# A change to a kernel

A Trainium2 kernel in raw Bass. Each change is traced through the code before it is run; then its result is given, and at the end why.

## The inputs

From the reference program:

~~~python
D_MODEL = 1024
BATCH = 1
SEQ = 256
DEPTH = 1
CHUNK = 64
N_META = 16
Q_BLOCK = 128
HEAD_DIM = 64
N_HEADS_FOX = 8
N_HEADS_SB = 8
WIDTH_FOX = N_HEADS_FOX * HEAD_DIM
WIDTH_SB = N_HEADS_SB * HEAD_DIM
D_FF = 2816
CONV_WIDTH = 3
EPS = 1e-6
SPLIT_SIZES = (WIDTH_FOX, WIDTH_FOX, WIDTH_FOX, N_HEADS_FOX,
               WIDTH_SB, WIDTH_SB, WIDTH_SB, D_MODEL, D_MODEL)
PROJ_WIDTH = sum(SPLIT_SIZES)
SPLIT_POINTS = tuple(sum(SPLIT_SIZES[:i + 1]) for i in range(len(SPLIT_SIZES) - 1))
PLE_DIM = 256
N_DIFF_HEADS = 8
DIFF_HEAD_DIM = 64
DIFF_V_DIM = 2 * DIFF_HEAD_DIM
N_RET_HEADS = 4
RET_KEY_DIM = 128
RET_VAL_DIM = 2 * RET_KEY_DIM
D_FF_2 = 4 * D_MODEL
RET_CHUNK = 128
DIFF_QK_W = N_DIFF_HEADS * 2 * DIFF_HEAD_DIM
DIFF_V_W = N_DIFF_HEADS * DIFF_V_DIM
RET_QK_W = N_RET_HEADS * RET_KEY_DIM
RET_V_W = N_RET_HEADS * RET_VAL_DIM
D_IN = sum(IN_SPLITS)
_drawn_inputs = setup_inputs
def setup_inputs(seed=0):
    out = dict(first_inputs(seed))
    for name, value in second_inputs(seed + 1).items():
        if name != "x":
            out[name + "_2"] = value
    return out
def setup_inputs(seed=0):
    import zlib
    import numpy as np
    out = dict(_drawn_inputs(seed))
    spreads = {}
    factors = {'conv_b': 3.039,
     'g_mix_2': 5.298,
     'lam_q1_2': 200.0,
     'lam_k1_2': 5.993,
     'lam_q2_2': 40.84,
     'lam_k2_2': 23.877,
     'g_diff_sub_2': 190.3,
     'g_ret_sub_2': 37.996,
     'g_mlp_2': 13.837,
     'g_ple_2': 200.0,
     'w_ple_gate_2': 31.568,
     'p_2': 8.0,
     'w_ple_2': 8.0}
    for name, (base, spread) in spreads.items():
        noise = np.random.default_rng([zlib.crc32(name.encode()), seed]).standard_normal(out[name].shape)
        drawn = base * np.exp(spread * noise) if base else spread * noise
        out[name] = __import__('jax').numpy.asarray(drawn.astype(out[name].dtype))
    for name, factor in factors.items():
        out[name] = (out[name] * factor).astype(out[name].dtype)
    return out
~~~

## The kernel

This version passes the check below. Parts that the changes do not touch are left out, as marked.

~~~python
from contextlib import ExitStack
import numpy as np
import concourse.bass as bass
from concourse import mybir
P = 128
F32 = mybir.dt.float32
F32R = mybir.dt.float32r
ALU = mybir.AluOpType
ACT = mybir.ActivationFunctionType
AX = mybir.AxisListType
EXP_SET = "natural_log_exp_and_others"
SIG_SET = "sigmoid_and_others"
GELU_SET = "gelu_apprx_tanh_and_others"
NM = 16
L = 272
T0 = 14
LQ = L - T0
S = 256
KT = 8
# ... lines 20 to 25 left out
NRAW, NHL = 4, 4
# ... lines 27 to 60 left out
C_MMASK = C_DECAY + 4 * 384
C_SEL = C_MMASK + 128
NCST = C_SEL + 8
# ... lines 64 to 69 left out
def program(nc, wts, xT, cst, fcst, lamv, pT, out):
    ctx = ExitStack()
    with ctx:
        def sb(name, shape, dt=F32):
            return ctx.enter_context(nc.sbuf_tensor(name, shape, dt))
        def sem(name):
            return ctx.enter_context(nc.semaphore(name))
        raw = sb("raw", [P, NRAW, 1024])
        wh = sb("wh", [P, NHL, 1024], F32R)
        wl = sb("wl", [P, NHL, 1024], F32R)
        hT = sb("hT", [P, KT, L])
        xnh = sb("xnh", [P, KT, L], F32R)
        xnl = sb("xnl", [P, KT, L], F32R)
        a1h = sb("a1h", [P, KT, LQ], F32R)
        a1l = sb("a1l", [P, KT, LQ], F32R)
        a2h = sb("a2h", [P, KT, S], F32R)
        a2l = sb("a2l", [P, KT, S], F32R)
        qk = sb("qk", [P, 16, L])
        va = sb("va", [P, 12, 512])
        gt = sb("gt", [P, 16, LQ])
        gr = sb("gr", [P, KT, S])
        work = sb("work", [P, 8, 418])
        tmpb = sb("tmpb", [P, 6, L])
        rb = sb("rb", [P, 2, L])
        small = sb("small", [P, 64])
        smallh = sb("smallh", [P, 2, 64])
# ... lines 96 to 103 stand in the diff
        ident = csb[:, C_IDENT:C_IDENT + 128]
        ones = onesb[:, :]
        negu = csb[:, C_NEGU:C_NEGU + 128]
        negone = csb[:, C_NEG1:C_NEG1 + 128]
        fmask = csb[:, C_FMASK:C_FMASK + 416]
        dist = csb[:, C_DIST:C_DIST + 384]
        decay = csb[:, C_DECAY:C_DECAY + 4 * 384].rearrange("p (h n) -> p h n", h=4)
# ... lines 111 to 117 stand in the diff
        s_init, s_pad = sem("s_init"), sem("s_pad")
        s_hi, s_hid, s_lo, s_blk = sem("s_hi"), sem("s_hid"), sem("s_lo"), sem("s_blk")
        s_sqa, s_sqd, s_sq, s_sqp = sem("s_sqa"), sem("s_sqd"), sem("s_sq"), sem("s_sqp")
        s_sum, s_ln, s_rs = sem("s_sum"), sem("s_ln"), sem("s_rs")
        s_nt, s_xhi, s_xlo = sem("s_nt"), sem("s_xhi"), sem("s_xlo")
        s_meta = sem("s_meta")
        s_va, s_evA, s_evD = sem("s_va"), sem("s_evA"), sem("s_evD")
        s_fa, s_fd, s_selr = sem("s_fa"), sem("s_fd"), sem("s_selr")
        s_mq, s_mb, s_mtr, s_md, s_me = sem("s_mq"), sem("s_mb"), sem("s_mtr"), sem("s_md"), sem("s_me")
        s_z, s_ab, s_ex, s_lg, s_sp, s_mk = (sem(f"s_{n}") for n in ("z", "ab", "ex", "lg", "sp", "mk"))
        s_cum, s_e, s_emk, s_av, s_ohi, s_olo = (sem(f"s_{n}") for n in ("cum", "e", "emk", "av", "ohi", "olo"))
        s_fs, s_fb, s_fm, s_fe, s_fn = (sem(f"s_{n}") for n in ("fs", "fb", "fm", "fe", "fn"))
        s_ft, s_fx1, s_fx0 = sem("s_ft"), sem("s_fx1"), sem("s_fx0")
        s_gs = sem("s_gs")
        s_m1, s_m3, s_m3d = sem("s_m1"), sem("s_m3"), sem("s_m3d")
        s_mt, s_an, s_hp, s_hd = sem("s_mt"), sem("s_an"), sem("s_hp"), sem("s_hd")
        s_cv, s_ca, s_cb, s_gl, s_gv = (sem(f"s_{n}") for n in ("cv", "ca", "cb", "gl", "gv"))
        s_zh, s_zl, s_down = sem("s_zh"), sem("s_zl"), sem("s_down")
        s_lmd, s_lma = sem("s_lmd"), sem("s_lma")
        s_ds, s_db, s_dm, s_de, s_dn, s_dt, s_dc = (sem(f"s_{n}") for n in ("ds", "db", "dm", "de", "dn", "dt", "dc"))
        s_do, s_dx, s_dsq, s_dss, s_dv, s_dl = (sem(f"s_{n}") for n in ("do", "dx", "dsq", "dss", "dv", "dl"))
        s_dp, s_dr, s_dw, s_dh, s_ya = (sem(f"s_{n}") for n in ("dp", "dr", "dw", "dh", "ya"))
        s_rz, s_rp, s_ro, s_ry, s_rq, s_rss, s_rln, s_rrs, s_rn = (
            sem(f"s_{n}") for n in ("rz", "rp", "ro", "ry", "rq", "rss", "rln", "rrs", "rn"))
        s_pt = sem("s_pt")
        s_sg, s_sm, s_sh, s_yr = sem("s_sg"), sem("s_sm"), sem("s_sh"), sem("s_yr")
        s_x2, s_ph, s_pl, s_pp, s_rl, s_zq, s_x3 = (sem(f"s_{n}") for n in ("x2", "ph", "pl", "pp", "rl", "zq", "x3"))
        s_gg, s_gm, s_xf, s_fin = sem("s_gg"), sem("s_gm"), sem("s_xf"), sem("s_fin")
        def ev1(t):
            c = EV1[t]
            return (s_evA if c == "A" else s_evD), EV1[:t + 1].count(c)
# ... lines 149 to 152 left out
        xk = lambda k: hT[:, k, NM:L]
        pp = lambda k: qk[:, 8 + k, 0:S]
        QR = lambda h: va[:, 8 + h // 2, (h % 2) * 256:(h % 2) * 256 + 256]
        KR = lambda h: va[:, 10 + h // 2, (h % 2) * 256:(h % 2) * 256 + 256]
        B_S, B_T, B_O = (3, 4), (5, 6), 7
        B_Z = lambda h: 3 + h % 4
        SB_A = lambda h: work[:, 2 * (h % 4), 0:418]
        SB_E = lambda h: work[:, 2 * (h % 4) + 1, 0:418]
# ... lines 161 to 163 left out
        def tensor_engine(e):
            def mm(o, lhsT, rhs, start, stop):
                return e.matmul(o, lhsT, rhs, start=start, stop=stop, skip_group_check=True)
# ... lines 167 to 169 left out
            def tile(i, o, xh, xl, ks, kx=None, mid=None):
                e.wait_ge(s_lo, i + 1)
                s = i % NHL
                for n, k in enumerate(ks):
# ... lines 174 to 200 left out
            def values(i0, banks, starts, inst, meta=None, pump=None, m0=0):
                for q in range(4):
                    s = (i0 + q) % NHL
                    e.wait_ge(s_lo, i0 + q + 1)
                    for kk in range(2):
# ... lines 206 to 214 left out
                        if meta is not None:
                            e.wait_ge(s_meta, 4 * k + 2 + (2 if m0 == 0 else 0))
                            mm(bank[meta][:, :], a1h[:, k, m0:m0 + 128], mh, k == 0, False)
                            t = mm(bank[meta][:, :], a1h[:, k, m0:m0 + 128], ml, False, k == KT - 1)
                        if kk:
                            t.then_inc(s_blk, 1)
                        if pump:
                            pump(2 * q + kk)
            XH = lambda n0, n1: (lambda k: xnh[:, k, n0:n1])
            XL = lambda n0, n1: (lambda k: xnl[:, k, n0:n1])
            e.wait_ge(s_init, 1)
            warm(9, 6)
            for k in range(1, KT, 2):
                e.wait_ge(s_sq, (k + 1) // 2)
                t = mm(bank[7][:, 0:L], ones, qk[:, k, :], k == 1, k == KT - 1)
            t.then_inc(s_sum, 1)
# ... lines 231 to 251 stand in the diff
                mm(z[:, 0:418], negu, a, False, False)
# ... lines 253 to 269 stand in the diff
                if pair:
                    e.wait_ge(s_olo, pair)
                for c, (q0, a, b) in enumerate(SB_CK):
                    for h in (2 * pair, 2 * pair + 1):
                        lo = 64 * (h % 2)
                        t = mm(o[lo:lo + 64, q0:LQ], va[:, c, h * 64:h * 64 + 64], SB_E(h)[:, a:b], c == 0, c == 2)
                        if c == 2:
                            t.then_inc(s_av, 1)
            def meta_scores():
                e.wait_ge(*ev1(16))
                e.wait_ge(s_evA, EV1[:17].count("A"))
                e.wait_ge(s_e, 8)
                for h in range(8):
                    par, pair = h % 2, h // 2
                    o = bank[B_S[par]][0:2, pair * NM:(pair + 1) * NM]
                    t = mm(o, qk[64 * par:64 * par + 64, 8 + pair, 0:2], qk[64 * par:64 * par + 64, 12 + pair, 0:NM],
# ... lines 286 to 299 stand in the diff
                e.wait_ge(s_md, 7)
# ... lines 301 to 327 stand in the diff
                e.wait_ge(s_fn, 3 * h + 3)
                if h < 2:
                    e.wait_ge(s_md, 8)
                else:
                    e.wait_ge(s_fx1, h - 1)
                e.transpose(tb[:, 0:128], px[:, NM:144], ident)
                e.transpose(tb[:, 128:256], px[:, 144 + NM:144 + 144], ident)
# ... lines 335 to 356 stand in the diff
                elif p == META_AT + 1:
# ... lines 358 to 373 stand in the diff
                    e.wait_ge(s_va, 2)
                elif t == 1:
                    e.wait_ge(s_va, 3)
                elif t == 2:
                    e.wait_ge(s_va, 4)
                elif t == 3:
                    e.wait_ge(s_fa, 1)
                    e.wait_ge(s_fd, 1)
                else:
                    e.wait_ge(*ev1(t - 3))
                tile(B_F + t, bank[t % 3][:, 0:L - n0], XH(n0, L), XL(n0, L), range(KT),
                     mid=lambda: pump1(2 * t)).then_inc(s_blk, 1)
                pump1(2 * t + 1)
            A1H, A1L = (lambda k: a1h[:, k, :]), (lambda k: a1l[:, k, :])
            for m in range(8):
                ba, bb = (2 * m + 1) % 8, (2 * m) % 8
                if m == 0:
                    e.wait_ge(s_olo, 4)
                    e.wait_ge(*ev1(30))
                    e.wait_ge(*ev1(31))
                elif m == 1:
                    e.wait_ge(*ev1(32))
                    e.wait_ge(s_fx0, 8)
                elif m == 2:
                    e.wait_ge(s_fx1, 7)
                elif m == 3:
                    e.wait_ge(s_fx1, 8)
# ... lines 401 to 403 left out
                if m == 0:
                    e.wait_ge(s_olo, 8)
# ... lines 406 to 655 left out
        def scalar_engine(e):
            made = {"n": 0}
            def hi_to(n):
                for i in range(made["n"], min(n, N_BLOCKS)):
                    if i % 8 != 7:
# ... lines 661 to 663 left out
                        e.activation(wh[:, i % NHL, :], raw[:, i % NRAW, :], ACT.Copy).then_inc(s_hi, 1)
                made["n"] = max(made["n"], n)
            def root(n, b, cols, width):
                r = rb[:, n % 2, 0:cols]
                e.wait_ge(s_sum, n + 1)
                e.activation(r, b, ACT.Ln, bias=eps, scale=1.0 / width).then_inc(s_ln, 1)
                e.wait_ge(s_ln, n + 1)
                e.activation(r, r, ACT.Exp, scale=-0.5).then_inc(s_rs, 1)
            def halves_hi(inst, n, between=None):
                for k in range(KT + 1):
                    if between and k in between:
                        hi_to(between[k])
                    if k < KT:
                        e.wait_ge(s_nt, 8 * inst_nt(inst) + k + 1)
                        e.activation(xnh[:, k, 0:n], tmpb[:, k % 6, 0:n], ACT.Copy).then_inc(s_xhi, 1)
            e.preload_act_table_set(EXP_SET)
            for k in range(0, KT, 2):
                e.wait_ge(s_x[k // 4], 16)
                e.activation(qk[:, k, :], hT[:, k, :], ACT.Square).then_inc(s_sqa, 1)
            hi_to(1)
            e.wait_ge(s_col, 16)
            root(0, bank[7][:, 0:L], L, 1024)
            halves_hi(0, L, {2: 2, 5: 3})
# ... lines 687 to 693 stand in the diff
                e.activation(w0, bank[0][0:8, 0:L], ACT.Abs, bias=b8).then_inc(s_fa, 1)
                e.wait_ge(s_fa, 1)
                e.activation(w0, w0, ACT.Exp, scale=-1.0).then_inc(s_fa, 1)
                e.wait_ge(s_fa, 2)
                e.activation(w0, w0, ACT.Ln, bias=1.0).then_inc(s_fa, 1)
            def sb_softplus(h):
                a = SB_A(h)
                e.wait_ge(s_z, h + 1)
                if h >= 4:
                    e.wait_ge(s_cum, h - 3)
                e.activation(a, bank[B_Z(h)][:, 0:418], ACT.Abs).then_inc(s_ab, 1)
                e.wait_ge(s_ab, h + 1)
                e.activation(a, a, ACT.Exp, scale=-1.0).then_inc(s_ex, 1)
            def sb_log(h):
                a = SB_A(h)
                e.wait_ge(s_ex, h + 1)
                e.activation(a, a, ACT.Ln, bias=1.0).then_inc(s_lg, 1)
            def sb_exp(h):
                e.wait_ge(s_cum, h + 1)
                if h in (1, 3):
                    e.wait_ge(s_fd, 2)
                if h >= 4:
                    e.wait_ge(s_av, h - 3)
                e.activation(SB_E(h), bank[B_Z(h)][:, 0:418], ACT.Exp).then_inc(s_e, 1)
            def heads_hi(n, j):
                e.wait_ge(s_av, 2 * n + 2)
                e.activation(a1h[:, j, :], bank[B_O][:, 0:LQ], ACT.Copy).then_inc(s_ohi, 1)
            def meta_exp():
                w = work[0:2, 3, 0:128]
                e.wait_ge(s_md, 4)
                e.activation(w, w, ACT.Exp).then_inc(s_me, 1)
            def fox_exp(h):
                par = h % 2
                px = work[:, 4 * par, :]
                nb, sm = (small[:, 32 + 8 * par + 2 * i:34 + 8 * par + 2 * i] for i in (1, 2))
                e.wait_ge(s_fm, 3 * h + 3)
                for c, (a, b) in enumerate(CK):
                    e.activation(px[:, a:b], px[:, a:b], ACT.Exp, bias=nb[:, c:c + 1],
                                 accum_out=sm[:, c:c + 1]).then_inc(s_fe, 1)
            def fox_copy(h):
                par = h % 2
                e.wait_ge(s_ft, 2 * h + 1)
                if h >= 2:
                    e.wait_ge(s_av, 8 + h - 1)
                e.activation(work[:, 4 * par + 2, 0:384], bank[B_T[par]][:, 0:384], ACT.Copy).then_inc(s_fx1, 1)
            def sigmoids(ms, w):
                for m in ms:
                    e.wait_ge(*ev1(17 + m))
# ... lines 742 to 768 left out
            for t in range(33):
# ... lines 770 to 775 left out
                elif EV1[t] == "A":
                    e.wait_ge(s_blk, B_F + t + 1)
                    if t < 17:
                        e.activation(qk[:, (0 if t < 9 else 8) + m, 0:LQ], o[:, 0:LQ], ACT.Copy, scale=0.125).then_inc(s_evA, 1)
                    else:
                        e.activation(gt[:, t - 17, :], o[:, 0:LQ],
                                     ACT.Copy if t - 17 < RAW_GATES else ACT.Sigmoid).then_inc(s_evA, 1)
                pump1(2 * t + 1)
            sigmoids(range(2 * (66 - SIG_AT), RAW_GATES), LQ)
            def mix_hi(inst, m, n):
# ... lines 786 to 789 left out
                e.activation(xnh[:, m, 0:n], tmpb[:, 2 * m % 6, 0:n], ACT.Copy).then_inc(s_xhi, 1)
# ... lines 791 to 809 left out
            def square_sum(n, n0, n1):
                for k in range(KT):
# ... lines 812 to 815 left out
                    e.activation(qk[:, 8 + k, 0:n1 - n0], hT[:, k, n0:n1], ACT.Square).then_inc(s_sqa, 1)
# ... lines 817 to 821 left out
            def z_hi(n, zi, src, done, freed):
                e.wait_ge(done, n if done is s_gv else n - FF1)
                if freed is not None:
                    e.wait_ge(s_blk, freed + 1)
                e.activation(a2h[:, zi, :], src, ACT.Copy).then_inc(s_zh, 1)
            hi_to(B_FF + 5)
            for j in range(FF1 + LAG1):
                if j < FF1:
                    for half in range(2):
# ... lines 831 to 838 left out
                        e.activation(tmpb[:, slot, 0:S], bank[(2 * j + half) % 4][:, 2:2 + S], ACT.Identity,
                                     bias=ccol[:, c + 3:c + 4], scale=ccol[:, c + 2:c + 3]).then_inc(s_cv, 1)
# ... lines 841 to 862 left out
            for j in range(2):
                e.wait_ge(s_lmd, j + 1)
                e.activation(small[:, 51 + j:52 + j], small[:, 49 + j:50 + j], ACT.Exp).then_inc(s_lma, 1)
            def diff_slope(h):
                e.wait_ge(s_cst, 16)
                if h >= 2:
                    e.wait_ge(s_dm, 5 * (h - 2) + 4)
                e.activation(work[:, 4 * (h % 2) + 2, 0:384], dist, ACT.Copy, scale=2.0 ** (-(h + 1))).then_inc(s_db, 1)
# ... lines 871 to 879 left out
            def diff_copy(h):
# ... lines 881 to 883 left out
                e.activation(work[:, 4 * (h % 2) + 3, 0:384], bank[B_T2][:, 0:384], ACT.Copy).then_inc(s_dc, 1)
            def diff_square(h):
                e.wait_ge(s_dx, h + 1)
                e.activation(qk[:, 8 + h, 0:S], qk[:, h, 0:S], ACT.Square, scale=2.0 ** -10).then_inc(s_dsq, 1)
            def diff_logs(h):
                v1, v2 = tmpb[:, h % 6, 0:S], qk[:, 8 + h, 0:S]
                e.wait_ge(s_dv, 2 * h + 1)
                e.activation(v1, v1, ACT.Ln, bias=eps, scale=2.0 ** 13).then_inc(s_dl, 1)
                e.wait_ge(s_dv, 2 * h + 2)
                e.activation(v2, v2, ACT.Ln, scale=2.0 ** -50).then_inc(s_dl, 1)
# ... lines 894 to 904 left out
            def ret_root(h):
# ... lines 906 to 909 left out
                e.activation(r, bank[B_T2][:, 0:S], ACT.Ln, bias=eps, scale=1.0 / 256).then_inc(s_rln, 1)
                e.wait_ge(s_rln, h + 1)
                e.activation(r, r, ACT.Exp, scale=-0.5).then_inc(s_rrs, 1)
            def silu_sigmoid(m):
# ... lines 914 to 916 left out
                e.activation(tmpb[:, m % 6, 0:S], gr[:, m, :], ACT.Sigmoid).then_inc(s_sg, 1)
            def silu_hi(m):
                e.wait_ge(s_sm, 2 * m + 2)
                e.activation(a2h[:, m, :], tmpb[:, m % 6, 0:S], ACT.Copy).then_inc(s_sh, 1)
# ... lines 921 to 952 left out
            def proj2(t, i, p):
# ... lines 954 to 956 left out
                if EV2[t] == "A":
                    e.wait_ge(s_blk, i + 1)
                    if t < 16:
                        e.activation(qk[:, t // 2, 0:S], o, ACT.Copy, scale=0.125).then_inc(s_evA, 1)
                    elif t < 20:
                        e.activation(QR(t - 16), o, ACT.Copy).then_inc(s_evA, 1)
                    elif t < 24:
                        e.activation(KR(t - 20), o, ACT.Copy, scale=128 ** -0.5).then_inc(s_evA, 1)
                    elif t < 36:
                        e.activation(gr[:, t - 28, :], o, ACT.Copy).then_inc(s_evA, 1)
# ... lines 967 to 985 left out
            for k in range(2):
                e.activation(a1h[:, k, 0:S], qk[:, k, 0:S], ACT.Copy).then_inc(s_ph, 1)
# ... lines 988 to 998 left out
            def ple_copy(m, b):
# ... lines 1000 to 1003 left out
                e.activation(pp(m), bank[b][:, 0:S], ACT.Copy).then_inc(s_pp, 1)
# ... lines 1005 to 1010 left out
            for j in range(FF2 + LAG2):
                if j < FF2:
# ... lines 1013 to 1017 left out
                    e.activation(tmpb[:, j % 6, 0:S], bank[j % 4][:, 0:S], ACT.Relu).then_inc(s_rl, 1)
# ... lines 1019 to 1034 left out
            for m in range(8):
# ... lines 1036 to 1040 left out
                e.activation(tmpb[:, m % 6, 0:S], bank[GB[m % 7]][:, 0:S], ACT.Sigmoid).then_inc(s_gg, 1)
# ... lines 1042 to 1048 left out
        def vector_engine(e):
            made = {"n": 0}
            def lo_to(n):
                for i in range(made["n"], min(n, N_BLOCKS)):
                    hi, lo, src = wh[:, i % NHL, :], wl[:, i % NHL, :], raw[:, i % NRAW, :]
                    if i % 8 == 7:
                        e.wait_ge(s_raw[i % NRAW], 16 * (i // NRAW + 1))
                        e.wait_ge(s_blk, i - NHL + 1)
                        e.tensor_copy(hi, src).then_inc(s_hid, 1)
# ... lines 1058 to 1060 left out
                    e.tensor_tensor(lo, src, hi.bitcast(F32), ALU.subtract).then_inc(s_lo, 1)
                made["n"] = max(made["n"], n)
            def low(lo, src, hi):
                return e.tensor_tensor(lo, src, hi.bitcast(F32), ALU.subtract)
            def normalise(inst, n, src, gcol, r, root, ready=None, between=None):
                for k in range(KT + 1):
                    if between and k in between:
                        lo_to(between[k])
                    if k < KT:
# ... lines 1070 to 1075 left out
                        e.scalar_tensor_tensor(tmpb[:, k % 6, 0:n], src(k), ccol[:, gcol + k:gcol + k + 1], r,
                                               ALU.mult, ALU.mult).then_inc(s_nt, 1)
                    if k:
                        j = k - 1
                        e.wait_ge(s_xhi, 8 * inst + j + 1)
                        low(xnl[:, j, 0:n], tmpb[:, j % 6, 0:n], xnh[:, j, 0:n]).then_inc(s_xlo, 1)
            e.memset(ones, 1.0).then_inc(s_init, 1)
            e.memset(a1h[:, :, 0:128].bitcast(F32), 0.0).then_inc(s_init, 1)
            for k in range(1, KT, 2):
                e.wait_ge(s_x[k // 4], 16)
                e.tensor_tensor(qk[:, k, :], hT[:, k, :], hT[:, k, :], ALU.mult).then_inc(s_sqd, 1)
                e.wait_ge(s_sqd, (k + 1) // 2)
                e.wait_ge(s_sqa, (k + 1) // 2)
                e.tensor_tensor(qk[:, k, :], qk[:, k, :], qk[:, k - 1, :], ALU.add).then_inc(s_sq, 1)
            lo_to(1)
            e.wait_ge(s_col, 16)
            normalise(0, L, lambda k: hT[:, k, :], COL_G0, rb[:, 0, 0:L], 1, between={2: 2, 5: 3})
            def values_out(i0, n, dst, meta, banks):
                e.wait_ge(s_blk, i0 + 4)
                d, o = dst(0)[0:NM, :], bank[meta]
                e.wait_ge(s_pad, 3)
                e.tensor_copy(d, o[64:64 + NM, :]).then_inc(s_va, 1)
                e.wait_ge(s_va, n + 1)
                e.tensor_tensor(d, d, o[0:NM, :], ALU.add).then_inc(s_va, 1)
                for c, b in enumerate(banks):
                    e.tensor_copy(dst(1 + c), bank[b][:, :]).then_inc(s_va, 1)
            for q in range(4):
                lo_to(B_VB + q + 4)
            values_out(B_VB, 0, lambda c: va[:, (2, 0, 1)[c], :], 0, (1, 2))
            for q in range(4):
                lo_to(B_VA + q + 4)
            values_out(B_VA, 4, lambda c: va[:, 3 + c, :], 3, (4, 5))
            def forget():
                w0, w1 = work[0:8, 3, 0:L], work[0:8, 7, 0:L]
                e.wait_ge(s_blk, B_F + 1)
                e.wait_ge(s_fa, 1)
# ... lines 1112 to 1130 stand in the diff
                e.scalar_tensor_tensor(a, bank[B_Z(h)][:, 0:418], 0.0, a, ALU.max, ALU.add).then_inc(s_sp, 1)
            def heads_lo(n, j):
                e.wait_ge(s_ohi, n + 1)
                low(a1l[:, j, :], bank[B_O][:, 0:LQ], a1h[:, j, :]).then_inc(s_olo, 1)
            def meta_softmax():
                w = work[0:2, 3, 0:128]
                w3 = w.rearrange("p (h k) -> p h k", k=NM)
                mx, sm = small[0:2, 0:8], small[0:2, 8:16]
                bc = lambda a: a.unsqueeze(2).to_broadcast([2, 8, NM])
                e.wait_ge(s_mb, 1)
                for par in range(2):
                    dst = w.rearrange("p (q c k) -> p q c k", c=2, k=NM)[:, :, par, :]
                    src = bank[B_S[par]][0:2, 0:64].rearrange("p (q k) -> p q k", k=NM)
                    msk = mmask[0:2, 0:64].rearrange("p (q k) -> p q k", k=NM)
                    e.tensor_tensor(dst, src, msk, ALU.add).then_inc(s_md, 1)
                e.wait_ge(s_md, 2)
                e.tensor_reduce(mx, w3, AX.X, ALU.max).then_inc(s_md, 1)
                e.wait_ge(s_md, 3)
                e.tensor_tensor(w3, w3, bc(mx), ALU.subtract).then_inc(s_md, 1)
                e.wait_ge(s_me, 1)
                e.tensor_reduce(sm, w3, AX.X, ALU.add).then_inc(s_md, 1)
# ... lines 1152 to 1154 left out
                e.tensor_tensor(w3, w3, bc(sm), ALU.mult).then_inc(s_md, 1)
            def meta_copy():
                e.wait_ge(s_mtr, 1)
                e.tensor_copy(small[0:NM, 16:32], bank[B_T[0]][0:NM, 0:16]).then_inc(s_md, 1)
            def fox_max(h):
                par = h % 2
                s, px = bank[B_S[par]], work[:, 4 * par, :]
                mx, nb = (small[:, 32 + 8 * par + 2 * i:34 + 8 * par + 2 * i] for i in range(2))
                e.wait_ge(s_fb, h + 1)
                if h >= 2:
                    e.wait_ge(s_ft, 2 * (h - 2) + 2)
                for c, (a, b) in enumerate(CK):
                    e.tensor_tensor_reduce(px[:, a:b], s[:, a:b], fmask[:, a:b], 1.0, NEG, ALU.add, ALU.max,
                                           mx[:, c:c + 1]).then_inc(s_fm, 1)
                e.wait_ge(s_fm, 3 * h + 2)
                e.tensor_scalar(nb, mx, -1.0, None, ALU.mult).then_inc(s_fm, 1)
            def fox_scale(h):
                par = h % 2
                px, sm = work[:, 4 * par, :], small[:, 32 + 8 * par + 4:34 + 8 * par + 4]
                e.wait_ge(s_fe, 2 * h + 2)
                e.reciprocal(sm, sm).then_inc(s_fn, 1)
                e.wait_ge(s_fn, 3 * h + 1)
                for c, (a, b) in enumerate(CK):
                    e.tensor_scalar(px[:, a:b], px[:, a:b], sm[:, c:c + 1], None, ALU.mult).then_inc(s_fn, 1)
            def fox_copy(h):
                par = h % 2
                e.wait_ge(s_ft, 2 * h + 2)
                if h >= 2:
                    e.wait_ge(s_av, 8 + h - 1)
                e.tensor_copy(work[0:NM, 4 * par + 3, 0:256], bank[B_S[par]][0:NM, 0:256]).then_inc(s_fx0, 1)
# ... lines 1185 to 1205 left out
            for t in range(33):
# ... lines 1207 to 1212 left out
                elif EV1[t] == "D":
                    e.wait_ge(s_blk, B_F + t + 1)
                    if t < 17:
                        k = kb[:, m, 0:L] if t < 9 else qk[:, 12 + m, 0:L]
                        e.tensor_copy(k, o[:, 0:L]).then_inc(s_evD, 1)
# ... lines 1218 to 1220 left out
            def gate_ready(m):
                for g in (m, 8 + m):
                    if g < RAW_GATES:
                        e.wait_ge(s_gs, g + 1)
                    else:
                        e.wait_ge(*ev1(17 + g))
            def mix(inst, m, n, oa, ob):
# ... lines 1228 to 1231 left out
                e.tensor_tensor(x1, oa, gt[:, m, 0:n], ALU.mult).then_inc(s_m1, 1)
                e.tensor_tensor(x2, ob, gt[:, 8 + m, 0:n], ALU.mult).then_inc(s_m1, 1)
                if m == 7:
                    e.wait_ge(s_m1, base + 16)
                    e.tensor_tensor(x1, x1, x2, ALU.add).then_inc(s_m3d, 1)
            def mix_lo(inst, m, n):
                e.wait_ge(s_xhi, 8 * inst + m + 1)
                low(xnl[:, m, 0:n], tmpb[:, 2 * m % 6, 0:n], xnh[:, m, 0:n]).then_inc(s_xlo, 1)
# ... lines 1240 to 1253 left out
            def add_normed(n, src, gcol, r, root, n0, n1):
                for k in range(KT):
# ... lines 1256 to 1260 left out
                    e.scalar_tensor_tensor(x, src(k), ccol[:, gcol + k:gcol + k + 1], r, ALU.mult, ALU.mult).then_inc(s_an, 1)
                    if k % 2:
                        e.wait_ge(s_an, 8 * n + k + 1)
                        e.tensor_tensor(hT[:, k, n0:n1], hT[:, k, n0:n1], x, ALU.add).then_inc(s_hd, 1)
# ... lines 1265 to 1268 left out
            def z_lo(n, zi, src):
                e.wait_ge(s_zh, n)
                low(a2l[:, zi, :], src, a2h[:, zi, :]).then_inc(s_zl, 1)
            lo_to(B_FF + 5)
            for j in range(FF1 + LAG1):
                if j < FF1:
                    for half in range(2):
# ... lines 1276 to 1281 left out
                        e.scalar_tensor_tensor(x, o[:, 1:1 + S], ccol[:, c + 1:c + 2], x, ALU.mult, ALU.add).then_inc(s_ca, 1)
                        e.wait_ge(s_ca, 2 * j + half + 1)
                        e.scalar_tensor_tensor(x, o[:, 0:S], ccol[:, c:c + 1], x, ALU.mult, ALU.add).then_inc(s_cb, 1)
# ... lines 1285 to 1289 left out
                    e.tensor_tensor(v, g, v, ALU.mult).then_inc(s_gv, 1)
# ... lines 1291 to 1294 left out
            for k in range(1, KT, 2):
                e.wait_ge(s_sqa, 20 + k + 1)
                e.tensor_tensor(qk[:, k, 0:S], qk[:, k, 0:S], qk[:, k - 1, 0:S], ALU.add).then_inc(s_sq, 1)
# ... lines 1298 to 1311 left out
            for j in range(2):
                e.tensor_tensor_reduce(lamb[:, 2 * j, :], lamb[:, 2 * j, :], lamb[:, 2 * j + 1, :], 1.0, 0.0, ALU.mult, ALU.add,
                                       small[:, 49 + j:50 + j]).then_inc(s_lmd, 1)
            e.wait_ge(s_lma, 2)
            e.tensor_tensor(lam, small[:, 51:52], small[:, 52:53], ALU.subtract).then_inc(s_lmd, 1)
            e.wait_ge(s_lmd, 3)
            e.tensor_scalar(lam, lam, 0.8 - 0.6, None, ALU.add).then_inc(s_lmd, 1)
            e.tensor_scalar(gdiff, ccol[:, COL_GDIFF:COL_GDIFF + 1], 1.0 - (0.8 - 0.6), None, ALU.mult).then_inc(s_lmd, 1)
# ... lines 1320 to 1462 left out
            for k in range(2):
                e.wait_ge(s_ph, k + 1)
                low(a1l[:, k, 0:S], qk[:, k, 0:S], a1h[:, k, 0:S]).then_inc(s_pl, 1)
            for m in range(8):
# ... lines 1467 to 1469 left out
                e.tensor_tensor(xk(m), xk(m), bank[W_OUT_BANK(m)][:, 0:S], ALU.add).then_inc(s_x2, 1)
# ... lines 1471 to 1473 left out
            for j in range(FF2 + LAG2):
                if j < FF2 and j > 1:
                    lo_to(up2(j) + 4)
                if j < FF2:
                    x = tmpb[:, j % 6, 0:S]
                    e.wait_ge(s_rl, j + 1)
                    e.tensor_tensor(x, x, x, ALU.mult).then_inc(s_zq, 1)
# ... lines 1481 to 1484 left out
            for m in range(8):
# ... lines 1486 to 1489 left out
                e.tensor_tensor(xk(m), xk(m), FD(m), ALU.add).then_inc(s_x3, 1)
# ... lines 1491 to 1493 left out
            for m in range(8):
# ... lines 1495 to 1499 left out
                e.tensor_tensor(x, x, pp(m), ALU.mult).then_inc(s_gm, 1)
                e.wait_ge(s_gm, m + 1)
                e.tensor_tensor(xk(m), xk(m), x, ALU.add).then_inc(s_xf, 1)
            e.wait_ge(s_xf, 8)
            e.wait_ge(s_sqp, 10 + 3)
            e.tensor_tensor(qk[:, 1 + 7 % 4, 0:S], xk(7), xk(7), ALU.mult).then_inc(s_sqd, 1)
            e.wait_ge(s_rs, 8)
            for k in range(KT):
                g = COL_GFIN + k
                e.scalar_tensor_tensor(xk(k), xk(k), ccol[:, g:g + 1], rb[:, 1, 0:S], ALU.mult, ALU.mult).then_inc(s_fin, 1)
        def gpsimd_engine(e):
            e.memset(a1h[:, :, 128:256].bitcast(F32), 0.0).then_inc(s_pad, 1)
            e.memset(kb[:, :, L:384], 0.0).then_inc(s_pad, 1)
            e.memset(va[:, 2, :], 0.0).then_inc(s_pad, 1)
            e.wait_ge(s_init, 2)
            e.wait_ge(s_pad, 1)
            for k in range(KT):
                e.wait_ge(s_xhi, k + 1)
                e.tensor_copy(a1h[:, k, 128:128 + NM], xnh[:, k, S:L]).then_inc(s_meta, 1)
                e.wait_ge(s_xlo, k + 1)
                e.tensor_copy(a1h[:, k, 192:192 + NM], xnl[:, k, S:L]).then_inc(s_meta, 1)
                e.tensor_copy(a1h[:, k, 0:NM], xnh[:, k, 0:NM]).then_inc(s_meta, 1)
                e.tensor_copy(a1h[:, k, 64:64 + NM], xnl[:, k, 0:NM]).then_inc(s_meta, 1)
# ... lines 1523 to 1525 left out
            def keep_causal(buf, done):
                keep(buf[:, 0:114], T0, 114).then_inc(done, 1)
                keep(buf[:, 258:386], 0, 128).then_inc(done, 1)
                keep(buf[:, 402:418], 0, 16).then_inc(done, 1)
            for p in range(66):
                for h in range(8):
# ... lines 1532 to 1535 left out
                    elif j == 5:
                        e.wait_ge(s_e, h + 1)
                        keep_causal(SB_E(h), s_emk)
            def mix_add(base, n):
                for m in range(7):
                    x1, x2 = tmpb[:, 2 * m % 6, 0:n], tmpb[:, (2 * m + 1) % 6, 0:n]
                    e.wait_ge(s_m1, base + 2 * m + 2)
                    e.tensor_tensor(x1, x1, x2, ALU.add).then_inc(s_m3, 1)
            def square_add(n, acc, first, cols, sq0):
                for m in range(1, KT - 2):
# ... lines 1546 to 1548 left out
                    e.tensor_tensor(qk[:, acc, 0:cols], qk[:, acc, 0:cols], qk[:, first + m % 4, 0:cols], ALU.add).then_inc(s_sqp, 1)
            def residual_add(n, n0, n1):
                for k in range(0, KT, 2):
                    e.wait_ge(s_an, 8 * n + k + 1)
                    e.tensor_tensor(hT[:, k, n0:n1], hT[:, k, n0:n1], tmpb[:, k % 6, 0:n1 - n0], ALU.add).then_inc(s_hp, 1)
# ... lines 1554 to 1557 left out
            for p in range(112):
                for h in range(8):
                    if p == DIFF_AT[h] + DIFF_AV[h] + 6:
                        v2 = qk[:, 8 + h, 0:S]
                        e.wait_ge(s_dl, 2 * h + 2)
                        e.tensor_tensor(v2, tmpb[:, h % 6, 0:S], v2, ALU.add).then_inc(s_dp, 1)
# ... lines 1564 to 1566 left out
        def sync_engine(e):
# ... lines 1568 to 1571 left out
            e.dma_start(hT[:, 0:4, :], xT[0:4].rearrange("k p t -> p k t")).then_inc(s_x[0], 16)
            e.dma_start(hT[:, 4:8, :], xT[4:8].rearrange("k p t -> p k t")).then_inc(s_x[1], 16)
# ... lines 1574 to 1576 left out
            e.dma_start(csb[:, :], cst).then_inc(s_cst, 16)
# ... lines 1578 to 1583 left out
            for k in (0, 1, 3, 5, 7):
                k0 = max(k - 1, min(k, 1))
                e.wait_ge(s_fin, k + 1)
                e.dma_start(out[k0:k + 1].rearrange("k p t -> p k t"), hT[:, k0:k + 1, NM:L]).then_inc(s_out, 16)
# ... lines 1588 to 1593 left out
def inst_nt(inst):
    return {0: 0, 2: 1, 3: 2, 5: 3, 6: 4}[inst]
def constants():
    c = np.zeros((P, NCST), np.float32)
    i = np.arange(P)
    c[:, C_IDENT:C_IDENT + P] = np.eye(P)
    c[:, C_NEGU:C_NEGU + P] = np.where(i[:, None] >= i[None, :], -1.0, 0.0)
    c[:, C_NEG1:C_NEG1 + P] = -1.0
    q1, q2 = NM + i[:, None], NM + P + i[:, None]
    c[:, C_FMASK:C_FMASK + 144] = np.where(np.arange(144)[None, :] <= q1, 0.0, NEG)
    c[:, C_FMASK + 144:C_FMASK + 416] = np.where(np.arange(L)[None, :] <= q2, 0.0, NEG)
    for q0, a, n in ((0, 0, 128), (128, 128, 256)):
        d = (q0 + i[:, None]) - np.arange(n)[None, :]
        c[:, C_DIST + a:C_DIST + a + n] = np.where(d >= 0, -d, NEG)
    log_gamma = np.log(1.0 - 2.0 ** (-5.0 - np.arange(4)))
    for h in range(4):
        for m0, a, n0, n in ((0, 0, 0, 256), (128, 256, 128, 128)):
# ... lines 1611 to 1617 stand in the diff
    from concourse.bass_utils import run_bass_kernel_spmd as _run
    a = {k: np.asarray(v) for k, v in inputs.items()}
    def stationary(w):
        k, m = w.shape
        return w.reshape(k // P, P, m // P, P).transpose(2, 1, 0, 3).reshape(m // P, P, k)
    def moving(w):
        return w.reshape(4, 2, P, 512).transpose(0, 2, 1, 3).reshape(4, P, 1024)
    def both(w0, w1):
        return np.stack([stationary(w0), stationary(w1)], 1).reshape(-1, P, 1024)
    w_in = a["w_in"][0]
    at = np.cumsum([0, 512, 512, 512, 8, 512, 512, 512, 1024, 1024])
    qa, ka, v_a, fa, qb, kb, v_b, ga, gb = (w_in[:, s:e] for s, e in zip(at[:-1], at[1:]))
    f_pad = np.concatenate([fa, np.zeros((1024, 120), np.float32)], 1)
    up = stationary(a["w_up"][0])
    down = a["w_down"][0].reshape(FF1, P, 1024)
    ff = []
# ... lines 1634 to 1639 left out
    at = np.cumsum([0, 1024, 1024, 1024, 512, 512, 1024, 1024, 1024, 1024])
# ... lines 1641 to 1650 left out
    wo = np.concatenate([a["w_o_fox"][0], a["w_o_sb"][0]], 0)
    wts = np.concatenate([
        moving(v_b), moving(v_a), stationary(f_pad), both(qb, kb), both(qa, ka),
        stationary(ga), stationary(gb), stationary(wo), stationary(a["w_out"][0]), np.stack(ff),
        moving(v2[:, 0:512]), moving(v2[:, 512:]), both(q2, k2), stationary(qr), stationary(kr),
        moving(vr[:, 0:512]), moving(vr[:, 512:]), stationary(g_r), stationary(g_a2), stationary(g_r2),
        np.stack([x for m in range(8) for x in (bd[m], br[m])]), stationary(a["w_out_2"][0]), wp[0:1], np.stack(ff2),
# ... lines 1658 to 1684 left out
~~~

## The check

Each version is built for the chip and then run in the instruction-level simulator with its race detector on. The run must end, and the outputs must be finite and agree with the reference within bounds. A version can fail by a data race, a semaphore race, a deadlock, NaN or inf, wrong values, a read of memory that it has not written, or a refusal by the build. The simulator fills memory that was never written with NaN and refuses most reads of bytes that still belong to an earlier tile.

## Change 1, to the kernel above

~~~diff
--- before.py
+++ after.py
@@ -96,8 +96,8 @@
         ccol = sb("ccol", [P, NCOL])
         csb = sb("csb", [P, NCST])
         onesb = sb("onesb", [P, 128])
-        cfh = a2h[0:8, :, :].rearrange("p a b -> p (a b)")[:, 0:4 * L].rearrange("p (a b) -> p a b", a=4)
-        selr = sb("selr", [8, 8], F32R)
+        cfh = a2h[0:40, :, :].rearrange("p a b -> p (a b)")[:, 0:L]
+        selr = sb("selr", [40, 8], F32R)
         lamb = gr[:, 0, :].rearrange("p (a b) -> p a b", a=4)
         kb = gr[:, 1:7, :].rearrange("p a b -> p (a b)").rearrange("p (m t) -> p m t", m=4)
         bank = [ctx.enter_context(nc.psum_tensor(f"bank{i}", [P, 512], F32)) for i in range(8)]
@@ -111,7 +111,7 @@
         mmask = csb[:, C_MMASK:C_MMASK + 128]
         eps = ccol[:, COL_EPS:COL_EPS + 1]
         b8 = ccol[0:8, COL_BF:COL_BF + 1]
-        c_sb, nc_sb = tmpb[0:8, 4, :], tmpb[0:8, 5, :]
+        nc_sb = tmpb[0:8, 5, :]
         s_raw = [sem(f"s_raw{i}") for i in range(NRAW)]
         s_x = [sem("s_x0"), sem("s_x1")]
         s_col, s_cst, s_lam, s_p, s_out = sem("s_col"), sem("s_cst"), sem("s_lam"), sem("s_p"), sem("s_out")
@@ -231,21 +231,21 @@
             warm(5, 6)
             values(B_VB, (1, 2), (0, 128), 0, meta=0, m0=128)
             values(B_VA, (4, 5), (NM, NM + 128), 0, meta=3)
-            def sb_scores(h):
-                pair, par = h // 2, h % 2
-                q = qk[64 * par:64 * par + 64, pair, :]
-                k = kb[64 * par:64 * par + 64, pair, :]
-                if par == 0:
-                    e.wait_ge(*ev1(1 + 2 * pair))
-                    e.wait_ge(*ev1(2 + 2 * pair))
-                if h == 0:
+            def sb_scores(pair):
+                h0 = 2 * pair
+                e.wait_ge(*ev1(1 + 2 * pair))
+                e.wait_ge(*ev1(2 + 2 * pair))
+                if pair == 0:
                     e.wait_ge(s_va, 8)
                     e.wait_ge(s_pad, 3)
-                elif h >= 4:
-                    e.wait_ge(s_e, h - 3)
+                elif pair >= 2:
+                    e.wait_ge(s_e, h0 - 2)
                 for c, (q0, a, b) in enumerate(SB_CK):
-                    t = mm(bank[B_Z(h)][:, a:b], k[:, 128 * c:128 * c + 128], q[:, q0:LQ], c == 0, False)
-                t.then_inc(s_z, 1)
+                    for h in (h0, h0 + 1):
+                        rows = slice(64 * (h % 2), 64 * (h % 2) + 64)
+                        t = mm(bank[B_Z(h)][:, a:b], kb[rows, pair, 128 * c:128 * c + 128], qk[rows, pair, q0:LQ], c == 0, False)
+                        if c == 2:
+                            t.then_inc(s_z, 1)
             def sb_cumsum(h):
                 z, a = bank[B_Z(h)], SB_A(h)
                 e.wait_ge(s_mk, 3 * h + 3)
@@ -253,17 +253,6 @@
                 mm(z[:, 114:258], negone, a[:, 258:402], False, False)
                 mm(z[:, 114:402].rearrange("p (r c) -> p r c", r=2)[:, :, 128:144], negone,
                    a[:, 402:418].unsqueeze(1).to_broadcast([P, 2, 16]), False, True).then_inc(s_cum, 1)
-            def av(h, par, v, p0, p1, first_cols=None):
-                lo, hi = 64 * par, 64 * par + 64
-                o = bank[B_O]
-                vs = lambda c, rows: v(c)[0:rows, h * 64:h * 64 + 64]
-                if first_cols is None:
-                    mm(o[lo:hi, 0:LQ], vs(0, NM), p0, True, False)
-                else:
-                    mm(o[lo:hi, 0:2], vs(0, NM), first_cols, True, False)
-                    mm(o[lo:hi, 2:LQ], vs(0, NM), p0, False, False)
-                mm(o[lo:hi, 2:LQ], vs(1, 128), p1[:, 0:256], False, False)
-                mm(o[lo:hi, 130:LQ], vs(2, 128), p1[:, 256:384], False, True).then_inc(s_av, 1)
             def sb_av(pair):
                 o = bank[B_O]
                 e.wait_ge(s_emk, 6 * pair + 6)
@@ -286,14 +275,13 @@
                            pair == 0, False)
                 t.then_inc(s_mq, 1)
             def meta_bias():
-                e.wait_ge(s_fd, 8)
+                e.wait_ge(s_fd, 5)
                 e.wait_ge(s_mq, 1)
                 for h in range(8):
                     par, pair = h % 2, h // 2
                     o = bank[B_S[par]][0:2, pair * NM:(pair + 1) * NM]
                     selh = csb[0:8, C_SEL + h:C_SEL + h + 1]
-                    mm(o, selh.to_broadcast([8, 2]), nc_sb[:, 0:NM], False, False)
-                    t = mm(o, c_sb[:, T0:NM], selh.to_broadcast([8, NM]), False, True)
+                    t = mm(o, selh.to_broadcast([8, 2]), nc_sb[:, 0:NM], False, True)
                 t.then_inc(s_mb, 1)
             def meta_turn():
                 w = work[0:2, 3, 0:128]
@@ -301,27 +289,21 @@
                 for h in range(8):
                     t = mm(bank[B_T[0]][0:NM, 2 * h:2 * h + 2], w[:, h * NM:(h + 1) * NM], ident[0:2, 0:2], h == 0, h == 7)
                 t.then_inc(s_mtr, 1)
-            def fox_scores(h):
-                pair, par = h // 2, h % 2
-                q = qk[64 * par:64 * par + 64, 8 + pair, :]
-                k = qk[64 * par:64 * par + 64, 12 + pair, :]
-                s = bank[B_S[par]]
-                if h < 2:
+            def fox_scores(pair):
+                heads = (2 * pair, 2 * pair + 1)
+                if pair == 0:
                     e.wait_ge(s_md, 2)
+                    e.wait_ge(s_selr, 2)
                 else:
-                    e.wait_ge(s_fx0, h - 1)
-                mm(s[:, 0:144], q[:, 2:130], k[:, 0:144], True, False)
-                mm(s[:, 144:416], q[:, 130:LQ], k[:, 0:L], False, False).then_inc(s_fs, 1)
-            def fox_bias(h):
-                s, sel1 = bank[B_S[h % 2]], selr[:, h:h + 1]
-                e.wait_ge(s_fs, h + 1)
-                e.wait_ge(s_selr, 1)
-                for j in range(2):
-                    mm(s[:, 0:144], sel1.to_broadcast([8, 128]), cfh[:, 2 + j, 0:144], False, False)
-                    mm(s[:, 144:416], sel1.to_broadcast([8, 128]), cfh[:, 2 + j, 0:L], False, False)
-                    mm(s[:, 0:144], cfh[:, j, NM:144], sel1.to_broadcast([8, 144]), False, False)
-                    t = mm(s[:, 144:416], cfh[:, j, 144:L], sel1.to_broadcast([8, L]), False, j == 1)
-                t.then_inc(s_fb, 1)
+                    e.wait_ge(s_fx0, 2 * pair)
+                for a, b, q0, q1, n in ((0, 144, 2, 130, 144), (144, 416, 130, LQ, L)):
+                    for h in heads:
+                        rows = slice(64 * (h % 2), 64 * (h % 2) + 64)
+                        mm(bank[B_S[h % 2]][:, a:b], qk[rows, 8 + pair, q0:q1], qk[rows, 12 + pair, 0:n], a == 0, False)
+                for h in heads:
+                    s, sel1 = bank[B_S[h % 2]], selr[:, h:h + 1].to_broadcast([40, 128])
+                    mm(s[:, 0:144], sel1, cfh[:, 0:144], False, False)
+                    mm(s[:, 144:416], sel1, cfh[:, 0:L], False, True).then_inc(s_fb, 1)
             def fox_turn(h):
                 par = h % 2
                 s, tb, px = bank[B_S[par]], bank[B_T[par]], work[:, 4 * par, :]
@@ -335,22 +317,32 @@
                 e.transpose(tb[:, 256:384], px[:, 144 + 144:416], ident).then_inc(s_ft, 1)
                 e.transpose(s[:, 0:128], px[:, 0:128], ident)
                 e.transpose(s[:, 128:256], px[:, 144:144 + 128], ident).then_inc(s_ft, 1)
-            def fox_av(h):
-                pair, par = h // 2, h % 2
-                e.wait_ge(s_fx1, h + 1)
-                e.wait_ge(s_fx0, h + 1)
-                if par == 0:
-                    e.wait_ge(s_olo, 4 + pair)
-                av(h, par, lambda c: va[:, 3 + c, :], work[0:NM, 4 * par + 3, 0:256], work[:, 4 * par + 2, 0:384],
-                   small[0:NM, 16 + 2 * h:18 + 2 * h])
+            def fox_av(pair):
+                o = bank[B_O]
+                e.wait_ge(s_fx1, 2 * pair + 2)
+                e.wait_ge(s_fx0, 2 * pair + 2)
+                e.wait_ge(s_olo, 4 + pair)
+                for c, rows, q0, q1 in ((0, NM, 0, 2), (0, NM, 2, LQ), (1, P, 2, LQ), (2, P, 130, LQ)):
+                    for h in (2 * pair, 2 * pair + 1):
+                        lo, par = 64 * (h % 2), h % 2
+                        if q1 == 2:
+                            p = small[0:NM, 16 + 2 * h:18 + 2 * h]
+                        elif c == 0:
+                            p = work[0:NM, 4 * par + 3, 0:256]
+                        else:
+                            p = work[:, 4 * par + 2, 256 * c - 256:128 * c + 128]
+                        t = mm(o[lo:lo + 64, q0:q1], va[0:rows, 3 + c, h * 64:h * 64 + 64], p, q1 == 2, c == 2)
+                        if c == 2:
+                            t.then_inc(s_av, 1)
             def pump1(p):
-                for h in range(8):
+                for h in range(0, 8, 2):
                     j = p - SB_AT[h]
                     if j == 0:
-                        sb_scores(h)
+                        sb_scores(h // 2)
                     elif j == 5:
                         sb_cumsum(h)
-                    elif j == 7 and h % 2:
+                        sb_cumsum(h + 1)
+                    elif j == 7:
                         sb_av(h // 2)
                 if p == META_AT:
                     meta_scores()
@@ -358,16 +350,15 @@
                     meta_bias()
                 elif p == META_AT + 3:
                     meta_turn()
-                for h in range(8):
+                for h in range(0, 8, 2):
                     j = p - FOX_AT[h]
                     if j == 0:
-                        fox_scores(h)
-                    elif j == 1:
-                        fox_bias(h)
+                        fox_scores(h // 2)
                     elif j == 4:
                         fox_turn(h)
+                        fox_turn(h + 1)
                     elif j == 5:
-                        fox_av(h)
+                        fox_av(h // 2)
             for t in range(33):
                 n0 = 0 if t == 0 or (t < 17 and t % 2 == 0) else T0
                 if t == 0:
@@ -687,7 +678,8 @@
             for i in range(8):
                 hi_to(i + 4)
             e.wait_ge(s_cst, 16)
-            e.activation(selr[:, :], csb[0:8, C_SEL:C_SEL + 8], ACT.Copy).then_inc(s_selr, 1)
+            e.activation(selr[:, :], csb[0:40, C_SEL:C_SEL + 8], ACT.Copy).then_inc(s_selr, 1)
+            e.activation(cfh, hT[0:40, 0, :], ACT.Copy, scale=0.0).then_inc(s_selr, 1)
             def forget():
                 w0 = work[0:8, 3, 0:L]
                 e.wait_ge(s_blk, B_F + 1)
@@ -1112,19 +1104,15 @@
                 e.tensor_scalar(w1, bank[0][0:8, 0:L], b8, 0.0, ALU.add, ALU.min).then_inc(s_fd, 1)
                 e.wait_ge(s_fa, 3)
                 e.wait_ge(s_fd, 1)
-                e.tensor_tensor(w1, w1, w0, ALU.subtract).then_inc(s_fd, 1)
-                e.wait_ge(s_cst, 16)
+                e.tensor_tensor(w1, w0, w1, ALU.subtract).then_inc(s_fd, 1)
                 e.wait_ge(s_xlo, 8)
                 e.wait_ge(s_fd, 2)
-                e.tensor_tensor_scan(c_sb, onesb[0:8, 0:1].to_broadcast([8, L]), w1, 0.0, ALU.mult, ALU.add).then_inc(s_fd, 1)
+                e.tensor_tensor_scan(nc_sb, onesb[0:8, 0:1].to_broadcast([8, L]), w1, 0.0, ALU.mult, ALU.add).then_inc(s_fd, 1)
+                e.wait_ge(s_selr, 2)
                 e.wait_ge(s_fd, 3)
-                e.tensor_scalar(nc_sb, c_sb, -1.0, None, ALU.mult).then_inc(s_fd, 1)
-                for j, src in enumerate((c_sb, nc_sb)):
-                    hi, lo = cfh[:, 2 * j, :], cfh[:, 2 * j + 1, :]
-                    e.wait_ge(s_fd, 3 if j == 0 else 4)
-                    e.tensor_copy(hi, src).then_inc(s_fd, 1)
-                    e.wait_ge(s_fd, 5 + 2 * j)
-                    low(lo, src, hi).then_inc(s_fd, 1)
+                e.tensor_copy(cfh[0:8, :], nc_sb).then_inc(s_fd, 1)
+                e.wait_ge(s_fd, 4)
+                low(cfh[32:40, :], nc_sb, cfh[0:8, :]).then_inc(s_fd, 1)
             def sb_softplus(h):
                 a = SB_A(h)
                 e.wait_ge(s_lg, h + 1)
@@ -1611,7 +1599,7 @@
             rel = (n0 + np.arange(n)[None, :]) - (m0 + i[:, None])
             c[:, C_DECAY + h * 384 + a:C_DECAY + h * 384 + a + n] = np.where(rel >= 0, np.exp(log_gamma[h] * np.maximum(rel, 0)), 0.0)
     c[0:2, C_MMASK:C_MMASK + 128] = np.tile(np.where(np.arange(NM)[None, :] <= T0 + np.arange(2)[:, None], 0.0, NEG), (1, 8))
-    c[0:8, C_SEL:C_SEL + 8] = np.eye(8)
+    c[0:8, C_SEL:C_SEL + 8] = c[32:40, C_SEL:C_SEL + 8] = np.eye(8)
     return c
 def kernel(**inputs):
     import concourse.bacc as _bacc
~~~

### Trace

1. The hunks in diff order.
- Views: `cfh` becomes `a2h[0:40]`, columns 0:L. `selr` becomes [40, 8].
- `c_sb` goes, and `nc_sb` stays in `tmpb[0:8, 5]`.
- `sb_scores` works per pair, on banks 3 to 6, with `s_z` and `s_e`.
- `av` is removed.
- `meta_bias` waits `s_fd` 5 and uses one matmul per head.
- `fox_scores` and `fox_bias` merge over banks 3 and 4. `s_fs` loses its increment and its wait.
- `fox_av` works per pair in bank 7. `pump1` steps over even heads.
- ScalarE writes a [40, 8] `selr` and a zeroed `cfh`.
- VectorE's `forget` has five `s_fd` increments.
- Constants gain an identity block at rows 32 to 39.

2. Who fills the 40 rows of `cfh`? `e.activation(cfh, hT[0:40, 0, :], ACT.Copy, scale=0.0)` writes all 40 rows and 272 columns. `hT` slot 0 is finite input, and ScalarE has already waited on `s_x[0]`. VectorE waits `s_selr` 2, then writes rows 0:8 (hi) and, after `s_fd` 4, rows 32:40 (lo). Rows 8:32 stay zero. `selr` rows 8:32 are zero from `np.zeros`, behind `s_cst`. No unwritten byte enters the K=40 contraction.

3. Is `low(cfh[32:40, :], nc_sb, cfh[0:8, :])` legal? Both inputs start at partition 0, one quadrant, and only the output starts at 32. The Trainium skill's page on VectorE puts the hang on two SBUF inputs that start in different quadrants, which is not the case here. Legal.

4. Do the `s_fd` values agree? min gives 1, subtract 2, scan 3, copy 4, low 5. `meta_bias` waits 5. `sb_exp` for heads 1 and 3 waits 2, and tile 3 waits 1. The scan reads `w1` in work slot 7, which is `SB_E(3)`. `sb_exp(3)` also waits `s_cum` 4, which follows VectorE's `sb_softplus(3)`, queued after the scan. The removed `s_cst` wait guarded nothing the scan reads, since `onesb` is memset. This closes.

5. Is the arithmetic kept? `w0 - w1` is minus the log-sigmoid, so the scan gives minus c directly. Dropping c_q removes a constant per query row, and the row maximum that `fox_max` finds is subtracted in `fox_exp`, as `meta_softmax` subtracts its own. The hi row and the lo row are each selected once by the doubled identity. Values agree up to rounding.

6. `sb_scores(pair)`: pair 0 uses banks 3 and 4, pair 1 uses 5 and 6, pair 2 uses 3 and 4 again behind `s_e` >= 2, and pair 3 waits `s_e` 4. Each bank sees start only at c == 0; later chunks find clear bits and overwrite. `s_z` rises in head order. The two heads lie on row tiles 0 and 64 but in different banks. `sb_cumsum` later enters those banks behind `s_mk`, which follows the reads of the scores.

7. `fox_av(pair)`: for pair 0 the order is columns 0:2 (start), 2:258, then va chunk 4 with `work` 0:256, then chunk 5 with 256:384 into 130:258. The two heads use output partitions 0:64 and 64:128, separate quadrants, so start for one does not clear the other. `s_av` reaches 9 and 10. `fox_copy(2)` waits 9 and `fox_copy(3)` waits 10. Pair 3 ends at 16, matching `heads_hi`. K=16 and K=128 both include row group 0, so they are not disjoint row tiles.

8. Can the new pairing deadlock? PE now runs `fox_turn(h + 1)` and `sb_cumsum(h + 1)` at the even head's step, while the other engines still go by their own pumps. The tables `SB_AT` and `FOX_AT` are in left-out lines, so a stagger within a pair cannot be judged. Nothing printed shows a cycle.

9. `fox_scores`, the removed `s_fs` wait. Before, `fox_bias` opened with `e.wait_ge(s_fs, h + 1)`, a wait by PE on its own score matmul. Now the order for pair 0 is: h0 0:144 (rows 0:64, bank 3), h1 0:144 (rows 64:128, bank 4), h0 144:416 (bank 3), h1 144:416 (rows 64:128, bank 4), then two bias matmuls on rows 0:40 into bank 3, then two on rows 0:40 into bank 4. Is the passage inside bank 4 ordered? The score comes from row groups 2 and 3, the bias from row groups 0 and 1: disjoint row tiles, same bank, all four quadrants. The waits in this function (`s_md`, `s_selr`, or `s_fx0` 2*pair) all stand before the scores, and none lies between.

10. Does queue order close it? The Trainium skill's PSUM page says different row tiles may not access one bank at the same time, that software must synchronise them, and that such writes raise the collision error. Its TensorE page lets matmuls on different row groups overlap while starting and ending in program order. The two bank-3 biases come between, which on chip may delay the bank-4 bias past the score, since they share row groups with the preceding h0 score. That is timing, not a wait. For bank 3 the score and bias share rows 0:64, so nothing arises there.

11. Comparison of the neighbours: `meta_bias` has a similar passage, K=64 on rows 64:128 followed by K=8 on rows 0:8 in bank 4, and it keeps `e.wait_ge(s_mq, 1)`. Accumulations at K=128 carry no self-wait. Of these two self-waits one is gone. Pairs 1 to 3 repeat the exposure.

12. Remaining reads: `fox_scores` pair 1 waits `s_fx0` 2, so both `B_S` banks have been copied out. `fox_max` waits `s_fb` h+1, incremented per head on the last bias matmul. The `cfh` reads follow `meta_bias` on PE, which waited `s_fd` 5. All ordered.

13. Weighing: masks, values, zero fill and counts hold. The one open access is the bias of each odd head into bank 4 straight after a score matmul from a disjoint row tile, with its only wait removed. If the detector treats PE queue order as sufficient, the version passes; if it holds row tiles to the bank rule, it reports a conflict on the first pair. The forecast is a PSUM bank conflict, with considerable doubt.

Verdict before the run: it fails with a data race (chance of passing: 45 in 100).

### Result

The version failed with a data race.

~~~text
PsumBankConflict: PSUM bank conflict (core 0): PE WRITE(bank4) and the earlier PE WRITE(bank4) both use PSUM bank 4, partitions 0-31, and nothing orders them: the earlier instruction is PE instruction #702 and engine PE is only synchronized with PE instructions through #666. PSUM collision: two Tensor Engine matmuls from different row tiles (stationary operands at SBUF partitions 64 and 0, tiling mode 64x128) write the same PSUM bank quadrant (partitions 0-127 and 0-127) without ordering. The PE array runs different row tiles of one tiling mode concurrently; on trn2 this is NRT error 1004 (PSUM_COLLISION) at 4 or more fp32 columns per matmul and silently wrong sums at 1-2 columns.
Prior Instruction I-5838 :  PE Matmult out=[dt.float32@bank4_set+144:[[512, 128], [1, 272]]] in=[dt.float32@qk_set+281792:[[4352, 64], [1, 272]], dt.float32@qk_set+280834:[[4352, 64], [1, 128]]] start_tensor_calc=False stop_tensor_calc=False tile_size=(64, 128) tile_position=(64, 0) 
Current Instruction I-5841 :  PE Matmult out=[dt.float32@bank4_set:[[512, 128], [1, 144]]] in=[dt.float32r@a2h_set:[[2048, 40], [1, 144]], dt.float32r@selr_set+1:[[8, 40], [0, 128]]] start_tensor_calc=False stop_tensor_calc=False tile_size=(64, 128) tile_position=(0, 0) 
~~~

## Trying a fix

Step 9 found it: #702 is head 1's score into bank 4 columns 144:416 from partition 64, and the current write is its bias into 0:144 from partition 0. PE is synchronized only through #666. The odd head needs the removed `s_fs` wait in every pair.

~~~diff
--- before.py
+++ after.py
@@ -300,6 +300,9 @@
                     for h in heads:
                         rows = slice(64 * (h % 2), 64 * (h % 2) + 64)
-                        mm(bank[B_S[h % 2]][:, a:b], qk[rows, 8 + pair, q0:q1], qk[rows, 12 + pair, 0:n], a == 0, False)
+                        t = mm(bank[B_S[h % 2]][:, a:b], qk[rows, 8 + pair, q0:q1], qk[rows, 12 + pair, 0:n], a == 0, False)
+                t.then_inc(s_fs, 1)
                 for h in heads:
+                    if h % 2:
+                        e.wait_ge(s_fs, pair + 1)
                     s, sel1 = bank[B_S[h % 2]], selr[:, h:h + 1].to_broadcast([40, 128])
                     mm(s[:, 0:144], sel1, cfh[:, 0:144], False, False)
~~~

The last score of each pair is the odd head's, so its increment covers both odd scores, and the wait stands before the odd bias. The count is `pair + 1`, one increment per pair, already issued by PE, so the wait cannot block forever. The even head keeps one row tile. The remaining risk is a later fault hidden by this stop, mainly a stall from the stagger inside a pair, since `FOX_AT` is not printed. Chance of passing: 84 in 100.

The patched version passed the check.

The pass confirms that ordering the odd head's bias after its score closes the conflict, and that the count `pair + 1` holds in the simulator; it was not run on a chip. The patch cures the fault and keeps the pairing. TensorE now waits for that score before it issues the odd head's bias and whatever follows it. The bias could instead be moved to partition 64, with its operands placed there. The feared stall did not appear.

## Why change 1 failed

The deciding rule is on the Trainium skill's PSUM page and in the message: different row tiles of one tiling mode may not write one bank quadrant at once, and software must order them. Disjoint columns do not help. In the passing kernel `e.wait_ge(s_fs, h + 1)` in `fox_bias` ordered the bias after the score; the change deleted it, and also widened the bias from 8 rows to 40, which the message shows in the score's tiling mode, (64, 128). The page gives real harm for such overlap (error 1004); whether this pair overlaps on a chip, with two bank-3 matmuls between, is not run.

The trace in hindsight. The forecast was right, for the right cause. Step 9 decided it, with step 10's rule. The result settles step 13's doubt: the checker does not accept TensorE queue order across row tiles of one tiling mode in one bank quadrant, even with two other matmuls between. Step 6's claim that `s_mk` follows the score reads, and step 8's open deadlock question, rested on left-out lines. The patched version leaves the paired `pump1` alone and passes, so it shows no deadlock in the simulator.

To carry over. When a change regroups matmuls or drops TensorE's wait on its own semaphore, list the row tile and the output quadrants of every matmul per PSUM bank.
